# A change to a kernel

A Trainium2 kernel in raw Bass. Each change is traced through the code before it is run; then its result is given, and at the end why.

## The inputs

From the reference program:

~~~python
D_MODEL = 2048
BATCH = 1
SEQ = 512
DEPTH = 1
GRID_W = 64
CTX_LEN = 256
HEAD_DIM = 128
A_Q_HEADS = 6
A_KV_HEADS = 2
B_Q_HEADS = 6
B_KV_HEADS = 2
CONV_CH = D_MODEL - (A_Q_HEADS + B_Q_HEADS) * HEAD_DIM
CONV_WIDTH = 3
WINDOW = 128
Q_BLOCK = 128
ROPE_BASE = 10000.0
ROPE_PAIRS = HEAD_DIM // 4
NORM_EPS = 1e-6
NEG_INF = -1e30
ATTN_SCALE = HEAD_DIM ** -0.5
FFN_HIDDEN = ((8 * D_MODEL + 3 * 256 - 1) // (3 * 256)) * 256
KV_W_A = A_KV_HEADS * HEAD_DIM
KV_W_B = B_KV_HEADS * HEAD_DIM
OFF_AK = 0
OFF_AV = OFF_AK + KV_W_A
OFF_BK = OFF_AV + KV_W_A
OFF_BV = OFF_BK + KV_W_B
KV_COLS = OFF_BV + KV_W_B
OFF_AQ = KV_COLS
OFF_BQ = OFF_AQ + A_Q_HEADS * HEAD_DIM
OFF_CONV = OFF_BQ + B_Q_HEADS * HEAD_DIM
IN_COLS = OFF_CONV + 3 * CONV_CH
N_MOD = 6
kernel_name = "hybrid_parallel_groups_dit_block"
_drawn_inputs = setup_inputs
def setup_inputs(seed: int = 0) -> dict:
    key = jax.random.key(seed)
    ks = jax.random.split(key, 20)
    f32 = jnp.float32
    D, F, L = D_MODEL, FFN_HIDDEN, DEPTH
    def nrm(k, shape, scale):
        return jax.random.normal(k, shape, f32) * scale
    return {
        "x": nrm(ks[0], (BATCH, SEQ, D), 1.0),
        "c": nrm(ks[1], (BATCH, D), 1.0),
        "ctx": nrm(ks[2], (BATCH, CTX_LEN, D), 1.0),
        "c_ctx": nrm(ks[3], (D,), 1.0),
        "w_ada": nrm(ks[4], (L, D, N_MOD * D), D ** -0.5),
        "b_ada": nrm(ks[5], (L, N_MOD * D), 0.01),
        "g_mix_pre": 1.0 + nrm(ks[6], (L, D), 0.02),
        "g_mix_post": 1.0 + nrm(ks[7], (L, D), 0.02),
        "g_ffn_pre": 1.0 + nrm(ks[8], (L, D), 0.02),
        "g_ffn_post": 1.0 + nrm(ks[9], (L, D), 0.02),
        "w_in": nrm(ks[10], (L, D, IN_COLS), D ** -0.5),
        "q_norm": 1.0 + nrm(ks[11], (L, HEAD_DIM), 0.02),
        "k_norm": 1.0 + nrm(ks[12], (L, HEAD_DIM), 0.02),
        "sink": nrm(ks[13], (L, B_Q_HEADS), 1.0),
        "conv_w": nrm(ks[14], (L, CONV_WIDTH, CONV_CH), CONV_WIDTH ** -0.5),
        "w_out": nrm(ks[15], (L, D, D), D ** -0.5),
        "w_gate": nrm(ks[16], (L, D, F), D ** -0.5),
        "w_up": nrm(ks[17], (L, D, F), D ** -0.5),
        "w_down": nrm(ks[18], (L, F, D), F ** -0.5),
    }
def setup_inputs(seed=0):
    import zlib
    import numpy as np
    out = dict(_drawn_inputs(seed))
    spreads = {}
    factors = {'b_ada': 3.278,
     'g_mix_pre': 3.392,
     'g_mix_post': 4.75,
     'g_ffn_pre': 4.723,
     'g_ffn_post': 58.927,
     'q_norm': 35.022,
     'k_norm': 102.883,
     'sink': 8.0}
    for name, (base, spread) in spreads.items():
        noise = np.random.default_rng([zlib.crc32(name.encode()), seed]).standard_normal(out[name].shape)
        drawn = base * np.exp(spread * noise) if base else spread * noise
        out[name] = __import__('jax').numpy.asarray(drawn.astype(out[name].dtype))
    for name, factor in factors.items():
        out[name] = (out[name] * factor).astype(out[name].dtype)
    return out
~~~

## The kernel

This version passes the check below. Parts that the changes do not touch are left out, as marked.

~~~python
from contextlib import ExitStack
import concourse.bass as bass
from concourse import mybir
ALU = mybir.AluOpType
ACT = mybir.ActivationFunctionType
AX = mybir.AxisListType
F32 = mybir.dt.float32
F32R = mybir.dt.float32r
P = 128
D = 2048
KC = D // P
SEQ = 512
CTX = 256
TOK = SEQ + CTX
NQB = SEQ // P
HEADS = 12
A_HEADS = 6
GROUP = 3
FFN = 5632
# ... lines 20 to 22 left out
UCOLS = 256
UCH = 4
UNIT = UCH * UCOLS
RING = 4
ADA0_UNITS = 64
IN_JOBS = 16
OUT_JOBS = 8
GROUPS = FFN // (4 * P)
GROUP_UNITS = 24
U_IN = ADA0_UNITS
U_OUT = U_IN + 4 * IN_JOBS
U_FFN = U_OUT + 4 * OUT_JOBS
U_END = U_FFN + GROUPS * GROUP_UNITS
# ... lines 36 to 42 stand in the diff
R_QKV = R_C + 32768
R_STAGE = R_QKV + 49152
R_WHI = R_STAGE + 16384
R_WLO = R_WHI + 16384
# ... lines 47 to 50 left out
    return v % 2, ADA0_UNITS // 4 + v // 2 + 1
def ada_steps(u):
    if u < U_Q:
# ... lines 54 to 60 stand in the diff
    h, n = divmod(i, NQB)
    if h < A_HEADS:
        return 0, SEQ
    lo, hi = max(n - 1, 0), min(n + 2, NQB)
    return P * lo, P * (hi - lo)
def hybrid_block(nc, a, out):
    ctx = ExitStack()
    def sb(name, shape, at, dt=F32):
        return nc.alloc_sbuf_tensor_at(name, shape, dt, offset=at)
    def sem(name):
        return ctx.enter_context(nc.semaphore(name))
    with ctx:
        PS = ctx.enter_context(nc.psum_tensor("PS", [P, 8, 512], F32))
        psf = PS[:, :, :].rearrange("p b n -> p (b n)")
        xtok = sb("xtok", [P, 6, D], R_H)
        junk = sb("junk", [P, D], R_H + 49152)
        row4 = sb("row4", [4, 1024], R_H + 57344)
# ... lines 78 to 85 stand in the diff
        qsq = sb("qsq", [P, 2, SEQ], R_C + 4096)
        qsw = sb("qsw", [P, 2, SEQ], R_C + 8192)
        gpre = sb("gpre", [P, 4, SEQ], R_C)
        gpost = sb("gpost", [P, 4, SEQ], R_C + 8192)
# ... lines 90 to 103 stand in the diff
        stage = sb("stage", [P, RING, UNIT], R_STAGE)
        whi = sb("whi", [P, RING, UNIT], R_WHI, F32R)
        wlo = sb("wlo", [P, RING, UNIT], R_WLO, F32R)
        rows = sb("rows", [P, 2, P], R_ACC)
        acc = sb("acc", [P, 1024], R_ACC)
        sg = sb("sg", [P, 2, SEQ], R_ACC)
        at = [R_SMALL]
        def small(name, shape, dt=F32):
            n = 4
            for s in shape[1:]:
                n *= s
            t = sb(name, shape, at[0], dt)
            at[0] += (n + 31) // 32 * 32
            return t
        ident = small("ident", [P, P])
        ones = small("ones", [P, P])
# ... lines 120 to 126 left out
        sil = small("sil", [P, 32])
        silp = small("silp", [P, 64 + 124], F32R)
        msum = small("msum", [P, 32, 4])
        modc = small("modc", [P, 96])
        modx = small("modx", [P, 32])
# ... lines 132 to 137 stand in the diff
        rsum = small("rsum", [P, 48])
        rinv = small("rinv", [P, 48])
        esink = small("esink", [P, 48])
# ... lines 141 to 143 left out
        g_mix_pre, g_mix_post = colB[:, 0:16], colB[:, 16:32]
# ... lines 145 to 149 left out
        v_in = a["w_in"].rearrange("(k p) n -> p k n", p=P)
        v_out = a["w_out"].rearrange("(k p) n -> p k n", p=P)
        v_gate = a["w_gate"].rearrange("(k p) n -> p k n", p=P)
# ... lines 153 to 158 stand in the diff
        x2_in = sem("x2_in")
        stage_in = [sem(f"stage_in{s}") for s in range(RING)]
        ada_in = [sem(f"ada_in{s}") for s in range(2)]
# ... lines 162 to 167 left out
        lo_ready = sem("lo_ready")
        unit_used = sem("unit_used")
# ... lines 170 to 176 left out
        mods = sem("mods")
# ... lines 178 to 182 left out
        mod_add = sem("mod_add")
        bank_act = sem("bank_act")
        bank_dve = sem("bank_dve")
# ... lines 186 to 198 left out
        p_done = sem("p_done")
        es_done = sem("es_done")
        pn_done = sem("pn_done")
        pt_turned = sem("pt_turned")
        pt_lat = sem("pt_lat")
        pt_ctx = sem("pt_ctx")
# ... lines 205 to 218 stand in the diff
        gate_done = sem("gate_done")
        hid_done = sem("hid_done")
        hid_hi = sem("hid_hi")
        hid_lo = sem("hid_lo")
        facc_done = sem("facc_done")
# ... lines 224 to 234 stand in the diff
        def _(sp):
            def w_load(slot, src):
                sp.dma_start(stage[:, slot, :].rearrange("p (k n) -> p k n", k=UCH), src).then_inc(stage_in[slot], 16)
            for b in range(4):
                for k in range(KC):
                    u = 16 * b + k
                    if u >= RING:
                        sp.wait_ge(lo_ready, u - RING + 1)
                    sp.dma_start(stage[:, u % RING, :], v_ada[:, k, 1024 * b:1024 * b + 1024])\
                        .then_inc(stage_in[u % RING], 16)
            for q in range(2):
                sp.wait_ge(lo_ready, U_IN - 3 + q)
                w_load(q, v_in[:, 4 * q:4 * q + 4, 0:UCOLS])
            for q in (2, 3):
                sp.wait_ge(lo_ready, U_IN + q - 1)
                w_load(q % 2, v_in[:, 4 * q:4 * q + 4, 0:UCOLS])
            with sp.Fori(1, IN_JOBS) as j:
                for q in range(4):
                    sp.wait_ge(lo_ready, U_IN - 1 + q + 4 * j)
                    w_load(q % 2, v_in[:, 4 * q:4 * q + 4, bass.ds(j * UCOLS, UCOLS)])
# ... lines 255 to 261 stand in the diff
                r = 0
                for pair in range(2):
                    for w in (v_gate, v_up):
                        for q in range(4):
                            sp.wait_ge(lo_ready, U_FFN - 3 + r + GROUP_UNITS * g)
                            w_load(r % RING, w[:, 4 * q:4 * q + 4, bass.ds(512 * g + UCOLS * pair, UCOLS)])
                            r += 1
                for d in range(8):
                    sp.wait_ge(lo_ready, U_FFN - 3 + r + GROUP_UNITS * g)
                    w_load(r % RING, v_down[:, bass.ds(4 * g, 4), UCOLS * d:UCOLS * d + UCOLS])
# ... lines 272 to 283 stand in the diff
            nc.gpsimd.memset(silp[:, :].bitcast(F32), 0.0).then_inc(setup, 1)
            pool.wait_ge(lo_ready, ADA0_UNITS)
            for k in range(KC):
# ... lines 287 to 289 left out
            with pool.Fori(1, 8) as b:
                for k in range(KC):
# ... lines 292 to 297 stand in the diff
                return nc.scalar.activation(dst, src, ACT.Copy)
            def split_hi(u, slot, count):
                act.wait_ge(stage_in[slot], 16 * count)
                act.wait_ge(unit_used, u - RING + 1)
                copy_(whi[:, u % RING, :], stage[:, slot, :]).then_inc(hi_ready, 1)
            def sqrt_(use, dst, src):
                act.wait_ge(rms, RSQRT_STEPS * use + 1)
                nc.scalar.activation(dst, src, ACT.Sqrt).then_inc(rms, 1)
            ld = lambda dst, src: act.dma_start(dst, src).then_inc(const_in, 16)
# ... lines 307 to 323 left out
            for t in range(6):
                src = a["x"][P * t:P * t + P, :] if t < 4 else a["ctx"][P * (t - 4):P * (t - 4) + P, :]
# ... lines 326 to 441 left out
            def exp_item(i):
# ... lines 443 to 451 left out
                nc.scalar.activation(prob[i % 3][:, 512 - w:TOK], psf[:, s0 + 512 - w:s0 + TOK], ACT.Exp,
                                     bias=nb[:, i:i + 1], scale=sc, accum_out=rsum[:, i:i + 1]).then_inc(p_done, 1)
                if h >= A_HEADS:
                    nc.scalar.activation(esink[:, i:i + 1], sinkc[:, h - A_HEADS:h - A_HEADS + 1], ACT.Exp,
                                         bias=nb[:, i:i + 1]).then_inc(es_done, 1)
# ... lines 457 to 464 left out
            def keep_o_hi(h):
                act.wait_ge(o_done, h + 1)
                copy_(hhi[:, h, :], PS[:, 6 + h % 2, :]).then_inc(o_hi, 1)
# ... lines 468 to 473 left out
                    keep_o_hi(i // 4 - 1)
            keep_o_hi(HEADS - 1)
# ... lines 476 to 487 stand in the diff
                    split_hi(u, *slot_in(u))
                else:
# ... lines 490 to 508 stand in the diff
                        act.wait_ge(unit_used, U_FFN + 1 + r + GROUP_UNITS * g)
                        act.wait_ge(hid_lo, 4 * g + 2 * half)
                        for s in range(2):
                            nc.scalar.activation(sg[:, s, :], PS[:, s, :], ACT.Silu).then_inc(gate_done, 1)
                    def upper(half):
                        for s in range(2):
                            act.wait_ge(hid_done, 4 * g + 2 * half + s + 1)
                            copy_(hidhi[:, 2 * half + s, :], sg[:, s, :]).then_inc(hid_hi, 1)
                    if r in (3, 11):
# ... lines 518 to 523 stand in the diff
                        copy_(whi[:, r % RING, :], stage[:, r % RING, :]).then_inc(hi_ready, 1)
# ... lines 525 to 543 stand in the diff
            def link(ins):
                own[0] += 1
                ins.then_inc(dchain, 1)
                dve.wait_ge(dchain, own[0])
            def split_lo(u, slot):
                dve.wait_ge(hi_ready, u + 1)
                nc.vector.tensor_tensor(wlo[:, u % RING, :], stage[:, slot, :], whi[:, u % RING, :].bitcast(F32),
                                        ALU.subtract).then_inc(lo_ready, 1)
            def rsqrt_head(use, dst, sums, n):
                nc.vector.tensor_scalar(dst, sums, 1.0 / n, EPS, ALU.mult, ALU.add).then_inc(rms, 1)
            def rsqrt_tail(use, mean, root, tmp):
                n = RSQRT_STEPS * use + 2
                steps = (
                    lambda: nc.vector.reciprocal(root, root),
                    lambda: nc.vector.tensor_tensor(tmp, root, root, ALU.mult),
                    lambda: nc.vector.tensor_tensor(tmp, tmp, mean, ALU.mult),
                    lambda: nc.vector.tensor_scalar(tmp, tmp, -0.5, 1.5, ALU.mult, ALU.add),
                    lambda: nc.vector.tensor_tensor(root, root, tmp, ALU.mult),
                )
                for step in steps:
                    dve.wait_ge(rms, n)
                    step().then_inc(rms, 1)
                    n += 1
                dve.wait_ge(rms, n)
# ... lines 568 to 623 left out
            def ada_step():
                n = seen[0]
                b, k = divmod(n, KC)
                seen[0] += 1
                w = stage[:, 2 + n % 2, :]
                if k == 0 and b:
                    mod_block(b - 1)
                dve.wait_ge(ada_in[n % 2], 16 * (n // 2 + 1))
                if n:
                    dve.wait_ge(ada_used, n)
                if k == 0:
                    nc.vector.tensor_scalar(acc[:], w, sil[:, k:k + 1], None, ALU.mult).then_inc(ada_used, 1)
# ... lines 636 to 638 left out
            def mod_block(b):
                dve.wait_ge(ada_sum, b + 1)
                nc.vector.tensor_tensor(modc[:, 32 + 8 * b:40 + 8 * b], PS[:, 6, 0:8],
                                        bA[:, 32 + 8 * b:40 + 8 * b], ALU.add).then_inc(mod_add, 1)
# ... lines 643 to 701 left out
            for u in range(U_IN + 4, U_OUT + 4):
# ... lines 703 to 735 left out
                    conv(1)
                if e == U_Q + 48:
                    z_job(11)
                for _ in range(ada_steps(u)):
                    ada_step()
                split_lo(u, slot_in(u)[0])
            conv(2)
            conv(3)
            for c in range(4):
                dve.wait_ge(o_hi, c + 1)
                dve.wait_ge(conv_y, c + 1)
                nc.vector.tensor_tensor(hlo[:, 12 + c, :], gpre[:, c, :], hhi[:, 12 + c, :].bitcast(F32),
                                        ALU.subtract).then_inc(o_lo, 1)
# ... lines 749 to 787 left out
            def keep_o_lo(h):
                dve.wait_ge(o_hi, 4 + h + 1)
                nc.vector.tensor_tensor(hlo[:, h, :], PS[:, 6 + h % 2, :], hhi[:, h, :].bitcast(F32), ALU.subtract)\
                    .then_inc(o_lo, 1)
            for i in range(4 * HEADS + LAG):
                if i < 4 * HEADS:
                    row_max(i)
                if 1 <= i <= 4 * HEADS:
                    normalise(i - 1)
                if i >= LAG:
                    keep_pt(i - LAG)
# ... lines 799 to 875 stand in the diff
                        half = r // 8
                        dve.wait_ge(unit_used, U_FFN + 1 + r + GROUP_UNITS * g)
                        for s in range(2):
                            dve.wait_ge(gate_done, 4 * g + 2 * half + s + 1)
                            nc.vector.tensor_tensor(sg[:, s, :], PS[:, 2 + s, :], sg[:, s, :], ALU.mult)\
                                .then_inc(hid_done, 1)
                        for s in range(2):
                            dve.wait_ge(hid_hi, 4 * g + 2 * half + s + 1)
                            nc.vector.tensor_tensor(hidlo[:, 2 * half + s, :], sg[:, s, :],
                                                    hidhi[:, 2 * half + s, :].bitcast(F32), ALU.subtract)\
                                .then_inc(hid_lo, 1)
                    if r >= 16:
                        d = r - 16
                        dve.wait_ge(unit_used, U_FFN + 1 + r + GROUP_UNITS * g)
                        for s in range(2):
                            y = facc[:, 2 * d + s, :]
                            nc.vector.tensor_tensor(y, PS[:, 2 * (d % 2) + s, :], y, ALU.add)\
# ... lines 893 to 898 stand in the diff
                                                whi[:, r % RING, :].bitcast(F32), ALU.subtract).then_inc(lo_ready, 1)
            with dve.Fori(0, GROUPS - 1) as g:
                ffn(g, False)
# ... lines 902 to 922 stand in the diff
            def three(dst, w, x, start, stop):
                (w_hi, w_lo), (x_hi, x_lo) = w, x
                mm(dst, w_hi, x_hi, start=start, stop=False)
                mm(dst, w_hi, x_lo, start=False, stop=False)
                return mm(dst, w_lo, x_hi, start=False, stop=stop)
# ... lines 928 to 934 left out
            def turn_rows(b):
                pe.wait_ge(row_kept, b + 1)
                for q in range(8):
                    n = 4 * (8 * b + q)
                    last = nc.tensor.transpose(PS[:, 6, n:n + 4], row4[:, P * q:P * q + P], ident[0:4, 0:4])
# ... lines 940 to 966 left out
            def ada_reduce(b):
                pe.wait_ge(ada_used, 16 * b + 16)
                pe.wait_ge(mod_add, b)
                for q in range(8):
                    last = mm(PS[:, 6, q:q + 1], acc[:, P * q:P * q + P], ones[:, 0:1], start=True, stop=True)
                last.then_inc(ada_sum, 1)
# ... lines 973 to 992 left out
            def v_units(b):
                for q in range(4):
                    u = U_IN + 8 * b + 4 + q
                    pe.wait_ge(lo_ready, u + 1)
                    for i in range(UCH):
# ... lines 998 to 1000 left out
                        for t in range(6):
# ... lines 1002 to 1005 left out
                            last = three(PS[:, 3 + t // 2, UCOLS * (t % 2):UCOLS * (t % 2) + UCOLS], x, w,
# ... lines 1007 to 1015 left out
            def banks_empty(n_act, n_dve):
                pe.wait_ge(bank_act, n_act)
                pe.wait_ge(bank_dve, n_dve)
# ... lines 1019 to 1023 left out
            v_units(1)
            banks_empty(8, 4)
            def product(banks, slot, q, first, last_, x=(hhi, hlo), chunk_ready=None):
# ... lines 1027 to 1033 stand in the diff
                return last
            def q_sum(j):
                pe.wait_ge(qsq_made, 2 * j + 2)
                for s in range(2):
                    for n in range(NQB):
                        c = NQB * (2 * j + s) + n
                        last = mm(PS[:, 7, c:c + 1], qsq[:, s, P * n:P * n + P], ones[:, 0:1], start=True, stop=True)
                last.then_inc(qsum, 1)
# ... lines 1042 to 1071 left out
            def turn(i):
# ... lines 1073 to 1080 left out
                for k in range(2):
                    last = nc.tensor.transpose(PS[:, 5, P * k:P * k + P], prob[i % 3][:, 512 + P * k:640 + P * k], ident[:])
                last.then_inc(pt_turned, 1)
            def values(h):
# ... lines 1085 to 1087 left out
                if h == 0:
                    pe.wait_ge(mod_add, 6)
                if h >= 2:
                    pe.wait_ge(o_lo, 4 + h - 1)
                o = PS[:, 6 + h % 2, :]
                mm(o, vv[:, 4, P * kv:P * kv + P], pt[:, h % 2, 4, :], start=True, stop=False)
                mm(o, vv[:, 5, P * kv:P * kv + P], pt[:, h % 2, 5, :], start=False, stop=False)
                for k in range(4):
                    q0, q1 = (0, SEQ) if h < A_HEADS else (P * max(k - 1, 0), P * min(k + 2, NQB))
# ... lines 1097 to 1176 stand in the diff
    inv = np.power(10000.0, -np.arange(pairs) / pairs).astype(np.float32)
    t = np.arange(SEQ)
    place = (t // grid_w, t % grid_w)
# ... lines 1180 to 1211 left out
~~~

## The check

Each version is built for the chip and then run in the instruction-level simulator with its race detector on. The run must end, and the outputs must be finite and agree with the reference within bounds. A version can fail by a data race, a semaphore race, a deadlock, NaN or inf, wrong values, a read of memory that it has not written, or a refusal by the build. The simulator fills memory that was never written with NaN and refuses most reads of bytes that still belong to an earlier tile. The race detector takes semaphore waits and drains, with what follows from them, as order. Queue order serves between TensorE's matmuls and transposes, except in the row-tile case below; on another engine it does not order a compute instruction's write after an earlier compute instruction's read, whatever the distance. It also counts as data races, when nothing orders them, two engines on one PSUM bank and 32-partition quadrant, reads included; two matmuls from different row tiles of one tiling mode into one bank and quadrant; and two Pool instructions in which different Q7 cores both read or both write the same 16 partitions, the cores being counted from each operand's start partition. A wait on an engine's compute instruction covers its earlier compute instructions. Most reads of SBUF or PSUM bytes last written under another tensor's name are refused, padding included.

## Change 1, to the kernel above

~~~diff
--- before.py
+++ after.py
@@ -36,7 +36,7 @@
 U_Q = U_IN + 16
 RSQRT_STEPS = 7
 LAG = 2
-H2_BUF = (6, 7, 1)
+OUT_ORDER = (3, 0, 1, 2)
 BASE = 16512
 R_H = BASE
 R_C = R_H + 65536
@@ -54,7 +54,9 @@
         return (3, 3, 2)[(u - U_IN - RING) % 3]
     if u < U_OUT:
         return (2, 1, 1, 1, 2, 1, 1, 1, 2, 1, 1, 2)[(u - U_Q) % 12]
-    return int(u < U_FFN)
+    if U_OUT + 5 <= u < U_OUT + 29:
+        return (2, 1, 1)[(u - U_OUT - 5) % 3]
+    return 0
 def ffn_fills(slot):
     return ADA0_UNITS // 4 + (2 * (IN_JOBS + OUT_JOBS) if slot < 2 else 0)
 def key_window(i):
@@ -78,8 +80,8 @@
         hhi = sb("hhi", [P, KC, SEQ], R_H, F32R)
         hlo = sb("hlo", [P, KC, SEQ], R_H + 32768, F32R)
         tsq = sb("tsq", [P, 2, SEQ], R_H)
-        tst = sb("tst", [P, 4, SEQ], R_H + 4096)
-        ostage = sb("ostage", [P, 2, NQB, 512], R_H + 16384)
+        fsum = sb("fsum", [P, SEQ], R_H + 4096)
+        otok = sb("otok", [P, NQB, D], R_H + 32768)
         chi = sb("chi", [P, KC, CTX], R_C, F32R)
         clo = sb("clo", [P, KC, CTX], R_C + 16384, F32R)
         qraw = sb("qraw", [P, 2, SEQ], R_C)
@@ -90,14 +92,16 @@
         zpad = sb("zpad", [P, 4, SEQ + 2], R_C + 16384)
         pt = sb("pt", [P, 2, 6, SEQ], R_C)
         prob = [sb(f"prob{n}", [P, TOK], R_C + 24576 + 3072 * n) for n in range(2)]
-        yT = sb("yT", [P, KC, SEQ], R_C)
+        ytok = sb("ytok", [P, NQB, D], R_C)
         xT = sb("xT", [P, KC, TOK], R_QKV)
         qT = sb("qT", [P, HEADS, SEQ], R_QKV)
         kT = sb("kT", [P, 4, TOK], R_QKV + 24576)
         vv = sb("vv", [P, 6, 512], R_QKV + 36864)
         ktmp = sb("ktmp", [P, 8, TOK], R_QKV)
         xtok2 = sb("xtok2", [P, NQB, D], R_QKV)
-        jst = sb("jst", [P, 8, SEQ], R_QKV + 32768)
+        grow = sb("grow", [P, D], R_QKV + 32768)
+        h2t = sb("h2t", [P, 3, SEQ], R_QKV + 32768)
+        diag = sb("diag", [P, KC, P], R_QKV + 40960)
         facc = sb("facc", [P, KC, SEQ], R_QKV)
         hidhi = sb("hidhi", [P, 4, SEQ], R_QKV + 32768, F32R)
         hidlo = sb("hidlo", [P, 4, SEQ], R_QKV + 40960, F32R)
@@ -132,6 +136,9 @@
         gain = small("gain", [P, 5, KC])
         xss = small("xss", [P, 4, 6])
         qss = small("qss", [P, 4, 24])
+        yss = small("yss", [P, NQB, OUT_JOBS])
+        tss = small("tss", [P, 3, 4, NQB])
+        ysq = small("ysq", [P, UCOLS])
         sinkc = small("sinkc", [P, A_HEADS])
         mx = small("mx", [P, 48])
         nb = small("nb", [P, 48])
@@ -153,6 +160,7 @@
         v_up = a["w_up"].rearrange("(k p) n -> p k n", p=P)
         v_down = a["w_down"].rearrange("(k p) n -> p k n", p=P)
         o_tok = out.rearrange("(t p) n -> p t n", p=P)
+        facc_tok = facc[:, :, :].rearrange("p (c t) n -> p c t n", c=4)
         const_in = sem("const_in")
         mask_in = sem("mask_in")
         x_in = [sem(f"x_in{t}") for t in range(6)]
@@ -205,14 +213,16 @@
         o_done = sem("o_done")
         o_hi = sem("o_hi")
         o_lo = sem("o_lo")
+        g_diag = sem("g_diag")
+        g_row = sem("g_row")
+        g_kept = sem("g_kept")
         y_sq = sem("y_sq")
-        y_sqsum = sem("y_sqsum")
-        y_stat = sem("y_stat")
-        x2_turned = sem("x2_turned")
-        x1_u = sem("x1_u")
+        y_gated = sem("y_gated")
         x1_done = sem("x1_done")
         x1_sq = sem("x1_sq")
-        x1_sum = sem("x1_sum")
+        x1_diag = sem("x1_diag")
+        facc_zero = sem("facc_zero")
+        h2_turned = sem("h2_turned")
         h2_t = sem("h2_t")
         h2_hi = sem("h2_hi")
         h2_lo = sem("h2_lo")
@@ -224,11 +234,12 @@
         f_sq = sem("f_sq")
         f_sqsum = sem("f_sqsum")
         f_stat = sem("f_stat")
-        f_out = sem("f_out")
-        o_turned = sem("o_turned")
-        o_act = sem("o_act")
-        o_dve = sem("o_dve")
-        stored = [sem(f"stored{s}") for s in range(2)]
+        f_scaled = sem("f_scaled")
+        f_turned = sem("f_turned")
+        f_kept_act = sem("f_kept_act")
+        f_kept_dve = sem("f_kept_dve")
+        o_made = sem("o_made")
+        stored = sem("stored")
         block = ctx.enter_context(nc.Block())
         N_CONST = 3 + 4 + 4 + 3 + 4
         @block.sync
@@ -255,7 +266,8 @@
             with sp.Fori(0, OUT_JOBS) as j:
                 for q in range(4):
                     sp.wait_ge(lo_ready, U_OUT - 1 + q + 4 * j)
-                    w_load(q % 2, v_out[:, 4 * q:4 * q + 4, bass.ds(j * UCOLS, UCOLS)])
+                    k = UCH * OUT_ORDER[q]
+                    w_load(q % 2, v_out[:, k:k + UCH, bass.ds(j * UCOLS, UCOLS)])
             sp.wait_ge(lo_ready, U_FFN)
             sp.wait_ge(ada_used, 128)
             def ffn_loads(g):
@@ -272,12 +284,10 @@
                     r += 1
             with sp.Fori(0, GROUPS) as g:
                 ffn_loads(g)
-            for c in range(4):
-                sp.wait_ge(o_act, 2 * c + 2)
-                sp.wait_ge(o_dve, 2 * c + 2)
-                sp.dma_start(o_tok[:, :, 512 * c:512 * c + 512], ostage[:, c % 2]).then_inc(stored[c % 2], 16)
-            sp.wait_ge(stored[0], 32)
-            sp.wait_ge(stored[1], 32)
+            for t in range(NQB):
+                sp.wait_ge(o_made, 2 * t + 2)
+                sp.dma_start(o_tok[:, t, :], otok[:, t, :]).then_inc(stored, 16)
+            sp.wait_ge(stored, 16 * NQB)
         @block.gpsimd
         def _(pool):
             nc.gpsimd.memset(ones[:], 1.0).then_inc(setup, 1)
@@ -292,6 +302,8 @@
                     pool.wait_ge(ada_used, k - 1 + 16 * b)
                     pool.dma_start(stage[:, 2 + k % 2, :], v_ada[:, k, bass.ds(4096 + 1024 * b, 1024)])\
                         .then_inc(ada_in[k % 2], 16)
+            pool.wait_ge(x1_done, NQB)
+            nc.gpsimd.memset(facc[:, :, :].rearrange("p c n -> p (c n)"), 0.0).then_inc(facc_zero, 1)
         @block.scalar
         def _(act):
             def copy_(dst, src):
@@ -476,12 +488,15 @@
             for t in range(NQB):
                 act.dma_start(xtok2[:, t, :], a["x"][P * t:P * t + P, :]).then_inc(x2_in, 16)
             def y_squares(j):
-                for s in range(2):
-                    n = 2 * j + s
-                    act.wait_ge(bank_dve, 4 + n + 1)
-                    if n >= 2:
-                        act.wait_ge(y_sqsum, n - 1)
-                    nc.scalar.activation(jst[:, s, :], yT[:, n, :], ACT.Square).then_inc(y_sq, 1)
+                for t in range(NQB):
+                    act.wait_ge(bank_dve, 4 + 2 * j + t // 2 + 1)
+                    if j or t:
+                        act.wait_ge(y_sq, NQB * j + t)
+                    nc.scalar.activation(ysq[:], ytok[:, t, UCOLS * j:UCOLS * j + UCOLS], ACT.Square,
+                                         accum_out=yss[:, t, j:j + 1]).then_inc(y_sq, 1)
+            def keep_gate_row(c):
+                act.wait_ge(g_row, c + 1)
+                copy_(grow[:, 512 * c:512 * c + 512], PS[:, 6 + c % 2, :]).then_inc(g_kept, 1)
             for u in range(U_OUT + 4, U_FFN + 4):
                 e = u - 3
                 if u < U_FFN:
@@ -490,19 +505,41 @@
                     act.wait_ge(stage_in[u - U_FFN], 16 * (ffn_fills(u - U_FFN) + 1))
                     act.wait_ge(unit_used, e)
                     copy_(whi[:, u % RING, :], stage[:, u - U_FFN, :]).then_inc(hi_ready, 1)
+                if e in (U_OUT + 3, U_OUT + 4):
+                    keep_gate_row(2 * (e - U_OUT - 3))
+                    keep_gate_row(2 * (e - U_OUT - 3) + 1)
                 if (e - U_OUT) % 4 == 0:
                     y_squares((e - U_OUT) // 4 - 1)
-            sqrt_(4, jst[:, 4, :], jst[:, 3, :])
+            sqrt_(4, tss[:, 0, 2, :], tss[:, 0, 1, :])
+            for t in range(NQB):
+                act.wait_ge(x1_done, t + 1)
+                if t:
+                    act.wait_ge(x1_sq, t)
+                nc.scalar.activation(junk[:], ytok[:, t, :], ACT.Square, accum_out=tss[:, 1, 0, t:t + 1])\
+                    .then_inc(x1_sq, 1)
+            sqrt_(5, tss[:, 1, 2, :], tss[:, 1, 1, :])
             for j in range(KC):
-                act.wait_ge(x1_done, j + 1)
-                if j >= 2:
-                    act.wait_ge(x1_sum, j - 1)
-                nc.scalar.activation(jst[:, j % 2, :], yT[:, j, :], ACT.Square).then_inc(x1_sq, 1)
-            sqrt_(5, jst[:, 4, :], jst[:, 3, :])
-            for j in range(KC):
+                act.wait_ge(h2_turned, j + 1)
+                if j >= 3:
+                    act.wait_ge(h2_lo, j - 2)
+                nc.scalar.activation(h2t[:, j % 3, :], PS[:, 4 + j % 2, :], ACT.Identity, bias=modc[:, 48 + j:49 + j],
+                                     scale=gain[:, 3, j:j + 1]).then_inc(h2_t, 1)
                 act.wait_ge(h2_t, j + 1)
-                nc.scalar.activation(hhi[:, j, :], jst[:, H2_BUF[j % 3], :], ACT.Identity, bias=modc[:, 48 + j:49 + j])\
-                    .then_inc(h2_hi, 1)
+                copy_(hhi[:, j, :], h2t[:, j % 3, :]).then_inc(h2_hi, 1)
+            def squares(d):
+                act.wait_ge(unit_used, U_END - 8)
+                for j in (2 * d, 2 * d + 1):
+                    act.wait_ge(facc_done, 16 * (GROUPS - 1) + j + 1)
+                    if j >= 2:
+                        act.wait_ge(f_sqsum, j - 1)
+                    nc.scalar.activation(tsq[:, j % 2, :], facc[:, j, :], ACT.Square).then_inc(f_sq, 1)
+                    act.wait_ge(f_sq, j + 1)
+                    nc.scalar.activation(facc[:, j, :], facc[:, j, :], ACT.Copy, scale=gain[:, 4, j:j + 1])\
+                        .then_inc(f_scaled, 1)
+            def keep_f(c):
+                act.wait_ge(f_turned, c + 1)
+                for t in range(2):
+                    copy_(facc_tok[:, c, t, :], PS[:, 4 + t, :]).then_inc(f_kept_act, 1)
             def ffn(g, last):
                 for r in range(GROUP_UNITS):
                     def silu(half):
@@ -518,6 +555,10 @@
                         silu(r // 8)
                     if r in (7, 15):
                         upper(r // 8)
+                    if last and r >= 16:
+                        squares(r - 16)
+                        if r in (18, 20, 22):
+                            keep_f(r // 2 - 9)
                     if not (last and r >= GROUP_UNITS - RING):
                         act.wait_ge(stage_in[r % RING], 16 * (ffn_fills(r % RING) + r // RING + 2) + 96 * g)
                         act.wait_ge(unit_used, U_FFN + 1 + r + GROUP_UNITS * g)
@@ -525,19 +566,7 @@
             with act.Fori(0, GROUPS - 1) as g:
                 ffn(g, False)
             ffn(GROUPS - 1, True)
-            act.wait_ge(unit_used, U_END - 8)
-            for j in range(KC):
-                act.wait_ge(facc_done, 16 * GROUPS + j + 1)
-                if j >= 2:
-                    act.wait_ge(f_sqsum, j - 1)
-                nc.scalar.activation(tsq[:, j % 2, :], facc[:, j, :], ACT.Square).then_inc(f_sq, 1)
-            sqrt_(6, tst[:, 1, :], tst[:, 0, :])
-            for c in range(4):
-                act.wait_ge(o_turned, c + 1)
-                if c >= 2:
-                    act.wait_ge(stored[c % 2], 16)
-                for t in range(2):
-                    copy_(ostage[:, c % 2, t, :], PS[:, 4 * (c % 2) + t, :]).then_inc(o_act, 1)
+            sqrt_(6, tss[:, 2, 2, :], tss[:, 2, 1, :])
         @block.vector
         def _(dve):
             own = [0]
@@ -799,77 +828,76 @@
                 if i % 4 == 0 and i > 4:
                     keep_o_lo(i // 4 - 2)
             keep_o_lo(HEADS - 1)
+            def gate_diag():
+                dve.wait_ge(mod_add, 2)
+                nc.vector.tensor_tensor(gain[:, 2, :], modc[:, 32:48], g_mix_post, ALU.mult).then_inc(mods, 1)
+                dve.wait_ge(mods, 5)
+                for k in range(KC):
+                    ins = nc.vector.tensor_scalar(diag[:, k, :], ident[:], gain[:, 2, k:k + 1], None, ALU.mult)
+                    if k % 4 == 3:
+                        ins.then_inc(g_diag, 1)
             def y_job(j):
                 dve.wait_ge(unit_used, U_OUT + 4 * j + 4)
                 for s in range(2):
-                    nc.vector.tensor_copy(yT[:, 2 * j + s, :], PS[:, 2 * (j % 2) + s, :]).then_inc(bank_dve, 1)
-            def y_sums(j):
-                for s in range(2):
-                    n = 2 * j + s
-                    dve.wait_ge(y_sq, n + 1)
-                    if n == 0:
-                        nc.vector.tensor_copy(jst[:, 2, :], jst[:, 0, :]).then_inc(y_sqsum, 1)
-                    else:
-                        dve.wait_ge(y_sqsum, n)
-                        nc.vector.tensor_tensor(jst[:, 2, :], jst[:, 2, :], jst[:, s, :], ALU.add)\
-                            .then_inc(y_sqsum, 1)
+                    nc.vector.tensor_copy(ytok[:, 2 * s:2 * s + 2, UCOLS * j:UCOLS * j + UCOLS],
+                                          PS[:, 2 * (j % 3) + s, :].rearrange("p (t n) -> p t n", t=2))\
+                        .then_inc(bank_dve, 1)
+            def y_gate(j):
+                dve.wait_ge(y_sq, NQB * j + NQB)
+                dve.wait_ge(g_kept, j // 2 + 1)
+                y = ytok[:, :, UCOLS * j:UCOLS * j + UCOLS]
+                g = grow[:, UCOLS * j:UCOLS * j + UCOLS].unsqueeze(1).broadcast_to([P, NQB, UCOLS])
+                nc.vector.tensor_tensor(y, y, g, ALU.mult).then_inc(y_gated, 1)
+            gate_diag()
             for u in range(U_OUT + 4, U_FFN + 4):
                 e = u - 3
                 if (e - U_OUT) % 4 == 0:
                     y_job((e - U_OUT) // 4 - 1)
-                if (e - U_OUT) % 4 == 1 and e > U_OUT + 4:
-                    y_sums((e - U_OUT) // 4 - 1)
+                if (e - U_OUT) % 4 == 2 and e > U_OUT + 4:
+                    y_gate((e - U_OUT) // 4 - 1)
                 for _ in range(ada_steps(u)):
                     ada_step()
+                if u == U_OUT + 29:
+                    mod_block(7)
                 split_lo(u, slot_in(u)[0] if u < U_FFN else u - U_FFN)
-            y_sums(OUT_JOBS - 1)
-            mod_block(7)
             dve.wait_ge(mod_add, 8)
-            nc.vector.tensor_tensor(gain[:, 2, :], modc[:, 32:48], g_mix_post, ALU.mult).then_inc(mods, 1)
             nc.vector.scalar_tensor_tensor(gain[:, 3, :], modc[:, 64:80], 1.0, g_ffn_pre, ALU.add, ALU.mult)\
                 .then_inc(mods, 1)
             nc.vector.tensor_tensor(gain[:, 4, :], modc[:, 80:96], g_ffn_post, ALU.mult).then_inc(mods, 1)
-            dve.wait_ge(mods, 7)
-            dve.wait_ge(y_stat, 1)
-            rsqrt_head(4, jst[:, 3, :], PS[:, 6, :], D)
-            rsqrt_tail(4, jst[:, 3, :], jst[:, 4, :], jst[:, 5, :])
-            for j in range(KC + 1):
-                if j < KC:
-                    if j >= 2:
-                        dve.wait_ge(x1_done, j - 1)
-                    nc.vector.scalar_tensor_tensor(jst[:, 6 + j % 2, :], yT[:, j, :], gain[:, 2, j:j + 1],
-                                                   jst[:, 4, :], ALU.mult, ALU.mult).then_inc(x1_u, 1)
-                if j:
-                    dve.wait_ge(x1_u, j)
-                    dve.wait_ge(x2_turned, j)
-                    nc.vector.tensor_tensor(yT[:, j - 1, :], PS[:, 4 + (j - 1) % 2, :], jst[:, 6 + (j - 1) % 2, :],
-                                            ALU.add).then_inc(x1_done, 1)
-            dve.wait_ge(x1_sum, KC)
-            rsqrt_head(5, jst[:, 3, :], PS[:, 7, :], D)
+            y_gate(OUT_JOBS - 1)
+            link(nc.vector.tensor_reduce(tss[:, 0, 0, :], yss[:, :, :], AX.X, ALU.add))
+            rsqrt_head(4, tss[:, 0, 1, :], tss[:, 0, 0, :], D)
+            rsqrt_tail(4, tss[:, 0, 1, :], tss[:, 0, 2, :], tss[:, 0, 3, :])
+            dve.wait_ge(y_gated, OUT_JOBS)
+            dve.wait_ge(x2_in, 16 * NQB)
+            for t in range(NQB):
+                nc.vector.scalar_tensor_tensor(ytok[:, t, :], ytok[:, t, :], tss[:, 0, 2, t:t + 1], xtok2[:, t, :],
+                                               ALU.mult, ALU.add).then_inc(x1_done, 1)
+            dve.wait_ge(x1_sq, NQB)
+            rsqrt_head(5, tss[:, 1, 1, :], tss[:, 1, 0, :], D)
+            rsqrt_tail(5, tss[:, 1, 1, :], tss[:, 1, 2, :], tss[:, 1, 3, :])
+            for t in range(NQB):
+                nc.vector.tensor_scalar(diag[:, t, :], ident[:], tss[:, 1, 2, t:t + 1], None, ALU.mult)\
+                    .then_inc(x1_diag, 1)
             for j in range(KC):
-                nc.vector.memset(facc[:, j, :], 0.0).then_inc(facc_done, 1)
-            rsqrt_tail(5, jst[:, 3, :], jst[:, 4, :], jst[:, 5, :])
-            for j in range(KC + 1):
-                if j < KC:
-                    if j >= 3:
-                        dve.wait_ge(h2_lo, j - 2)
-                    nc.vector.scalar_tensor_tensor(jst[:, H2_BUF[j % 3], :], yT[:, j, :], gain[:, 3, j:j + 1],
-                                                   jst[:, 4, :], ALU.mult, ALU.mult).then_inc(h2_t, 1)
-                if j:
-                    dve.wait_ge(h2_hi, j)
-                    nc.vector.scalar_tensor_tensor(hlo[:, j - 1, :], jst[:, H2_BUF[(j - 1) % 3], :],
-                                                   modc[:, 47 + j:48 + j], hhi[:, j - 1, :].bitcast(F32),
-                                                   ALU.add, ALU.subtract).then_inc(h2_lo, 1)
+                dve.wait_ge(h2_hi, j + 1)
+                nc.vector.tensor_tensor(hlo[:, j, :], h2t[:, j % 3, :], hhi[:, j, :].bitcast(F32), ALU.subtract)\
+                    .then_inc(h2_lo, 1)
+            dve.wait_ge(facc_zero, 1)
             def f_sums(d):
                 for s in range(2):
                     n = 2 * d + s
                     dve.wait_ge(f_sq, n + 1)
                     if n == 0:
-                        nc.vector.tensor_copy(tst[:, 3, :], tsq[:, 0, :]).then_inc(f_sqsum, 1)
+                        nc.vector.tensor_copy(fsum[:], tsq[:, 0, :]).then_inc(f_sqsum, 1)
                     else:
                         dve.wait_ge(f_sqsum, n)
-                        nc.vector.tensor_tensor(tst[:, 3, :], tst[:, 3, :], tsq[:, s, :], ALU.add)\
+                        nc.vector.tensor_tensor(fsum[:], fsum[:], tsq[:, s, :], ALU.add)\
                             .then_inc(f_sqsum, 1)
+            def keep_f(c):
+                dve.wait_ge(f_turned, c + 1)
+                for t in (2, 3):
+                    nc.vector.tensor_copy(facc_tok[:, c, t, :], PS[:, 4 + t, :]).then_inc(f_kept_dve, 1)
             def ffn(g, last):
                 for r in range(GROUP_UNITS):
                     if r in (7, 15):
@@ -893,6 +921,8 @@
                                 .then_inc(facc_done, 1)
                         if last and d:
                             f_sums(d - 1)
+                        if last and d in (2, 4, 6):
+                            keep_f(d // 2 - 1)
                     if not (last and r >= GROUP_UNITS - RING):
                         dve.wait_ge(hi_ready, U_FFN + RING + 1 + r + GROUP_UNITS * g)
                         nc.vector.tensor_tensor(wlo[:, r % RING, :], stage[:, r % RING, :],
@@ -902,21 +932,20 @@
             ffn(GROUPS - 1, True)
             f_sums(7)
             dve.wait_ge(f_stat, 1)
-            rsqrt_head(6, tst[:, 0, :], PS[:, 4, :], D)
-            rsqrt_tail(6, tst[:, 0, :], tst[:, 1, :], tst[:, 2, :])
-            def keep_out(c):
-                dve.wait_ge(o_turned, c + 1)
-                if c >= 2:
-                    dve.wait_ge(stored[c % 2], 16)
-                for t in (2, 3):
-                    nc.vector.tensor_copy(ostage[:, c % 2, t, :], PS[:, 4 * (c % 2) + t, :]).then_inc(o_dve, 1)
-            for j in range(KC):
-                link(nc.vector.scalar_tensor_tensor(facc[:, j, :], facc[:, j, :], gain[:, 4, j:j + 1], tst[:, 1, :],
-                                                    ALU.mult, ALU.mult))
-                nc.vector.tensor_tensor(facc[:, j, :], facc[:, j, :], yT[:, j, :], ALU.add).then_inc(f_out, 1)
-                if j % 4 == 1 and j > 4:
-                    keep_out(j // 4 - 1)
-            keep_out(3)
+            rsqrt_head(6, tss[:, 2, 1, :], PS[:, 0, 0:NQB], D)
+            rsqrt_tail(6, tss[:, 2, 1, :], tss[:, 2, 2, :], tss[:, 2, 3, :])
+            dve.wait_ge(f_kept_act, 6)
+            dve.wait_ge(f_kept_dve, 6)
+            dve.wait_ge(f_turned, 4)
+            for t in range(NQB):
+                r1 = tss[:, 2, 2, t:t + 1]
+                x1 = ytok[:, t, :]
+                nc.vector.scalar_tensor_tensor(otok[:, t, 0:1536].rearrange("p (c n) -> p c n", c=3),
+                                               facc_tok[:, 0:3, t, :], r1,
+                                               x1[:, 0:1536].rearrange("p (c n) -> p c n", c=3),
+                                               ALU.mult, ALU.add).then_inc(o_made, 1)
+                nc.vector.scalar_tensor_tensor(otok[:, t, 1536:D], PS[:, 4 + t, :], r1, x1[:, 1536:D],
+                                               ALU.mult, ALU.add).then_inc(o_made, 1)
         @block.tensor
         def _(pe):
             mm = nc.tensor.matmul
@@ -1027,7 +1056,7 @@
                 for i in range(UCH):
                     k = UCH * q + i
                     if chunk_ready:
-                        chunk_ready(i)
+                        chunk_ready(k)
                     for s in range(2):
                         last = three(PS[:, banks + s, :], wt(slot, i, s), (x[0][:, k, :], x[1][:, k, :]),
                                      first and i == 0, last_ and i == UCH - 1)
@@ -1097,80 +1126,120 @@
                     last = mm(o[:, q0:q1], vv[:, k, P * kv:P * kv + P], pt[:, h % 2, k, q0:q1], start=False,
                               stop=(k == 3))
                 last.then_inc(o_done, 1)
+            def out_unit(banks, q):
+                k0 = UCH * OUT_ORDER[q]
+                for i in range(UCH):
+                    k = k0 + i
+                    w = (whi[:, q, UCOLS * i:UCOLS * i + UCOLS], wlo[:, q, UCOLS * i:UCOLS * i + UCOLS])
+                    for t in range(NQB):
+                        o = (hhi[:, k, P * t:P * t + P], hlo[:, k, P * t:P * t + P])
+                        last = three(PS[:, banks + t // 2, UCOLS * (t % 2):UCOLS * (t % 2) + UCOLS], o, w,
+                                     (q, i, t % 2) == (0, 0, 0), (q, i, t % 2) == (3, UCH - 1, 1))
+                last.then_inc(unit_used, 1)
+            def first_out_unit(q, chunks):
+                pe.wait_ge(lo_ready, U_OUT + 1 + q)
+                pe.wait_ge(o_lo, chunks)
+                out_unit(0, q)
+            def gate_row(c):
+                pe.wait_ge(g_diag, c + 1)
+                if c >= 2:
+                    pe.wait_ge(g_kept, c - 1)
+                for i in range(4):
+                    last = mm(PS[:, 6 + c % 2, P * i:P * i + P], ones[:], diag[:, 4 * c + i, :], start=True, stop=True)
+                last.then_inc(g_row, 1)
             for i in range(4 * HEADS + LAG):
                 if i < 4 * HEADS:
                     scores(i)
                 if i % 4 == 2 and i > 4:
                     values(i // 4 - 1)
+                if i == 4 * HEADS + 1:
+                    pe.wait_ge(p_done, 4 * HEADS)
+                    first_out_unit(0, 4)
                 if i >= LAG:
                     turn(i - LAG)
+            first_out_unit(1, 4 + 4)
             values(HEADS - 1)
-            pe.wait_ge(o_lo, 4 + HEADS)
-            pe.wait_ge(p_done, 4 * HEADS)
-            with pe.Fori(0, 2) as i4:
-                for r in range(4):
-                    pe.wait_ge(bank_dve, 2 + 2 * r + 8 * i4)
+            first_out_unit(2, 4 + 8)
+            gate_row(0)
+            gate_row(1)
+            first_out_unit(3, 4 + HEADS)
+            gate_row(2)
+            gate_row(3)
+            pe.wait_ge(g_kept, 4)
+            pe.wait_ge(pt_lat, 4 * HEADS)
+            pe.wait_ge(pt_ctx, 4 * HEADS)
+            with pe.Fori(0, 2) as i3:
+                for r in range(3):
+                    if r == 2:
+                        pe.wait_ge(bank_dve, 4 + 2 + 6 * i3)
                     for q in range(4):
-                        n = 4 * r + q
-                        pe.wait_ge(lo_ready, U_OUT + 1 + n + 16 * i4)
-                        product(2 * (r % 2), n % RING, q, q == 0, q == 3).then_inc(unit_used, 1)
-                        if n == 13:
-                            ada_reduce(6 + i4)
-            def turn_x(j):
+                        pe.wait_ge(lo_ready, U_OUT + 5 + 4 * r + q + 12 * i3)
+                        out_unit(2 * ((r + 1) % 3), q)
+                    if r == 2:
+                        ada_reduce(6 + i3)
+            for q in range(4):
+                pe.wait_ge(lo_ready, U_FFN - 3 + q)
+                out_unit(2, q)
+            def turn_x1(j):
                 if j >= 2:
-                    pe.wait_ge(x1_done, j - 1)
+                    pe.wait_ge(h2_t, j - 1)
                 for t in range(NQB):
-                    last = nc.tensor.transpose(PS[:, 4 + j % 2, P * t:P * t + P], xtok2[:, t, P * j:P * j + P], ident[:])
-                last.then_inc(x2_turned, 1)
-            pe.wait_ge(x2_in, 64)
-            turn_x(0)
-            turn_x(1)
-            pe.wait_ge(y_sqsum, KC)
-            pe.wait_ge(mod_add, 8)
-            mm(PS[:, 6, :], ones[:], jst[:, 2, :], start=True, stop=True).then_inc(y_stat, 1)
-            for j in range(KC):
+                    last = mm(PS[:, 4 + j % 2, P * t:P * t + P], ytok[:, t, P * j:P * j + P], diag[:, t, :],
+                              start=True, stop=True)
+                last.then_inc(h2_turned, 1)
+            def h2_chunk(j):
                 if j + 2 < KC:
-                    turn_x(j + 2)
-                pe.wait_ge(x1_sq, j + 1)
-                mm(PS[:, 7, :], ones[:], jst[:, j % 2, :], start=(j == 0), stop=(j == KC - 1)).then_inc(x1_sum, 1)
-            def ffn(g):
+                    turn_x1(j + 2)
+                pe.wait_ge(h2_lo, j + 1)
+            pe.wait_ge(x1_diag, NQB)
+            turn_x1(0)
+            turn_x1(1)
+            def turn_f(c):
+                pe.wait_ge(f_scaled, 4 * c + 4)
+                if c:
+                    pe.wait_ge(f_kept_act, 2 * c)
+                    pe.wait_ge(f_kept_dve, 2 * c)
+                for t in range(NQB):
+                    for i in range(4):
+                        last = nc.tensor.transpose(PS[:, 4 + t, P * i:P * i + P],
+                                                   facc[:, 4 * c + i, P * t:P * t + P], ident[:])
+                last.then_inc(f_turned, 1)
+            def ffn(g, first=False, last=False):
                 r = 0
                 for job in range(4):
                     if job < 2:
-                        pe.wait_ge(facc_done, 14 + 2 * job + 16 * g)
+                        if not first:
+                            pe.wait_ge(facc_done, 16 * g - 2 + 2 * job)
                     elif job == 2:
                         pe.wait_ge(gate_done, 2 + 4 * g)
                     else:
                         pe.wait_ge(hid_done, 2 + 4 * g)
                     for q in range(4):
                         pe.wait_ge(lo_ready, U_FFN + 1 + r + GROUP_UNITS * g)
-                        if job == 0:
-                            pe.wait_ge(h2_lo, UCH * q + UCH)
-                        product(2 * (job % 2), r % RING, q, q == 0, q == 3).then_inc(unit_used, 1)
+                        product(2 * (job % 2), r % RING, q, q == 0, q == 3, (hhi, hlo),
+                                h2_chunk if first and job == 0 else None).then_inc(unit_used, 1)
                         r += 1
                 for d in range(8):
                     if d == 0:
                         pe.wait_ge(gate_done, 4 + 4 * g)
                     elif d >= 2:
-                        pe.wait_ge(facc_done, 16 + 2 * (d - 1) + 16 * g)
+                        pe.wait_ge(facc_done, 2 * (d - 1) + 16 * g)
                     pe.wait_ge(lo_ready, U_FFN + 1 + r + GROUP_UNITS * g)
                     product(2 * (d % 2), r % RING, 0, True, True, (hidhi, hidlo),
                             (lambda i: pe.wait_ge(hid_lo, 1 + i + 4 * g)) if d == 0 else None).then_inc(unit_used, 1)
                     r += 1
-            with pe.Fori(0, GROUPS) as g:
+                    if last and d in (2, 4, 6):
+                        turn_f(d // 2 - 1)
+            pe.wait_ge(bank_dve, 4 + 2 * OUT_JOBS)
+            ffn(0, first=True)
+            with pe.Fori(1, GROUPS - 1) as g:
                 ffn(g)
+            ffn(GROUPS - 1, last=True)
+            turn_f(3)
             pe.wait_ge(f_sqsum, KC)
-            mm(PS[:, 4, :], ones[:], tst[:, 3, :], start=True, stop=True).then_inc(f_stat, 1)
-            for c in range(4):
-                pe.wait_ge(f_out, 4 * c + 4)
-                if c >= 2:
-                    pe.wait_ge(o_act, 2 * (c - 1))
-                    pe.wait_ge(o_dve, 2 * (c - 1))
-                for t in range(NQB):
-                    for i in range(4):
-                        last = nc.tensor.transpose(PS[:, 4 * (c % 2) + t, P * i:P * i + P],
-                                                   facc[:, 4 * c + i, P * t:P * t + P], ident[:])
-                last.then_inc(o_turned, 1)
+            for t in range(NQB):
+                last = mm(PS[:, 0, t:t + 1], fsum[:, P * t:P * t + P], ones[:, 0:1], start=True, stop=True)
+            last.then_inc(f_stat, 1)
 def shape_constants():
     import numpy as np
     grid_w, pairs = 64, P // 4
~~~

### Trace

1. Hunks in order.
- Constants: `H2_BUF` becomes `OUT_ORDER = (3, 0, 1, 2)`.
- `ada_steps`: `int(u < U_FFN)` becomes `(2, 1, 1)` over `U_OUT + 5 <= u < U_OUT + 29`, else 0.
- Buffers: `fsum`, `otok`, `ytok`, `grow`, `h2t`, `diag`, `yss`, `tss`, `ysq` replace `tst`, `ostage`, `yT`, `jst`.
- Semaphores are renamed and added.
- SP: w_out chunks load in `OUT_ORDER`; stores go per token tile.
- Pool: memset of `facc` after `x1_done`.
- ACT: token-major squares, gate rows, h2 affine, FFN squares folded into the last group.
- DVE: `gate_diag`, `y_job`, `y_gate`, x1, `keep_f`, output.
- PE: `out_unit` during attention, `gate_row`, `turn_x1`, `turn_f`.

2. Space. `yss` is 128 B, `tss` 192 B, `ysq` 1024 B: 1344 B more in the small region. `R_SMALL` and several small tiles are left out, so no total can be formed. `otok` is 32768 B at R_H + 32768 and ends at R_C. `ytok` is 32768 B at R_C and ends at R_QKV. `grow` is 8192 B and `diag` starts at R_QKV + 40960, ending at R_STAGE. These fit their regions.

3. Ada step counts. The first loop is `for u in range(U_IN + 4, U_OUT + 4)`. For u = U_IN+4..U_IN+15 there are 12 trips of (3, 3, 2), giving 32 steps. For u = U_Q..U_OUT-1 there are 48 trips; the 12-cycle sums to 16, giving 64. So 96 steps are done when u reaches U_OUT. The old rule gave one each for U_OUT..U_FFN-1, 32 more. The new rule gives 24 trips of (2, 1, 1), also 32. The total is 128 both ways, which matches `sp.wait_ge(ada_used, 128)`.

4. The total agrees, but does the timing of the steps matter to a waiter? `ada_step` has `if k == 0 and b: mod_block(b - 1)`, so `mod_block(5)` runs at n = 96. In the old code n = 96 fell at u = U_OUT, still inside the first loop, because u = U_OUT..U_OUT+3 took steps 96..99 there. In the new code u = U_OUT..U_OUT+4 return 0. Step 96 first comes at u = U_OUT + 5, in the second loop `for u in range(U_OUT + 4, U_FFN + 4)`, which the DVE stream places after the attention loop and `keep_o_lo(HEADS - 1)`.

5. Who waits for that block? `mod_block` ends `.then_inc(mod_add, 1)`. Blocks 0..4 are called at n = 16, 32, 48, 64, 80, so mod_add is 5 when the first loop ends. The unchanged PE code in `values` reads `if h == 0: pe.wait_ge(mod_add, 6)`. That wait protects bank 6, since `mod_block` reads `PS[:, 6, 0:8]`, which `ada_reduce` wrote, and `values(0)` writes `PS[:, 6 + h % 2, :]`. No hunk alters it.

6. The PE loop by hand. For i = 0..5 there are `scores(i)` and `turn(i - 2)`. At i = 6, `i % 4 == 2 and i > 4` holds, so after `scores(6)` it runs `values(0)`, which waits for mod_add 6 with the value 5. PE issues nothing more.

7. Can DVE still get to n = 96? Its attention loop runs `row_max(i)`, `normalise(i - 1)`, `keep_pt(i - LAG)`; at i = 8, `keep_o_lo(0)` begins `dve.wait_ge(o_hi, 5)`. ACT raises o_hi past 4 in `keep_o_hi(0)`, which begins `act.wait_ge(o_done, 1)`. Only `last.then_inc(o_done, 1)` at the end of `values` supplies that. So DVE needs o_hi, ACT needs o_done, PE needs mod_add, and mod_add needs DVE beyond its attention loop. The cycle is closed whatever the timing; the bodies of `row_max` and the others can only stop DVE earlier.

8. Could a left-out line call `mod_block(5)`? The printed `ada_step` calls it unconditionally at n = 96, so in the passing kernel a further call would add a second increment and take the same sum into modc again. The printed calls give exactly blocks 0..6 from `ada_step` and 7 explicitly. Lines 703 to 735 and 749 to 787 are not shown, but nothing printed suggests a duplicate. The new explicit call is only `mod_block(7)` at u == U_OUT + 29.

9. Would PE supply the earlier part? `ada_reduce(5)` needs ada_used 96, reached before u = U_OUT, so ada_sum 6 is attainable if its call is among the left-out lines. It does not help, as the missing increment is DVE's.

10. `gate_diag`, after attention: `dve.wait_ge(mod_add, 2)` holds at 5. `mods` goes from 4 to 5 with gain 2, and the `mods` 5 wait fits. `diag` overlays `vv`, whose last reader `values(11)` precedes o_hi 16, on which `keep_o_lo(11)` waits. This place is sound.

11. Out units. `first_out_unit(0, 4)` at i = 49 takes chunks 12..15, kept by the conv increments of o_lo; banks 0 and 1 are free after `p_done` 48. `y_job(0)` waits for unit_used U_OUT + 4, after `values(11)`, so `ytok` may overwrite `pt` and `prob`. The three bank pairs come from `2 * ((r + 1) % 3)` = 2, 4, 0, matching `2 * (j % 3)` for j = 1, 2, 3.

12. x1 and h2. `junk` lies on hlo chunks 8..11; the DVE writes of `hlo` come after `dve.wait_ge(x1_sq, NQB)`. `h2t` overlays `grow`; ACT writes it after h2_turned, hence after x1_diag, which follows the last `y_gate` read. The Pool memset of `facc` waits for x1_done 4, after the last read of `xtok2`.

13. FFN tail. `facc_done` loses the 16 memset increments, and the waits drop by 16: `2 * (d - 1) + 16 * g` for PE, `16 * (GROUPS - 1) + j + 1` for ACT. `turn_f(c)` reads facc chunks 4c..4c+3, and `keep_f` writes the same chunks after f_turned c + 1. `otok` overlays `hlo`, and its writer waits for f_turned 4. These close.

14. Legality. GpSimd touches only SBUF in its memset. The PSUM-sourced `scalar_tensor_tensor` has one PSUM tensor input, within the PSUM page's limit in the Trainium skill. A build refusal is not indicated by the printed lines.

15. Weighing. The stop at `values(0)` is met in the attention phase, before nearly all the new code runs, and on every schedule: mod_add stays at 5 while PE waits for 6, and DVE waits on PE through ACT. The remaining doubts are the small-region total and a hidden `mod_block(5)`. The forecast is a deadlock.

Verdict before the run: it deadlocks (chance of passing: 4 in 100).

### Result

The version deadlocked.

~~~text
DeadlockException: Deadlock detected!
simulate(): machine quiescent with 42 timeline(s) still parked — deadlock:
  core 0 I-11061: parked on SemWait { wait: SyncWait { sync_type: semaphore, id: 121, ant_name: Some("lo_ready"), wait_mode: sem_ge_reg, wait_value: None, wait_reg: Some("SP_tmp_312") }, receive_overhead_ns: 0 }
  core 0 I-11083: parked on SemWait { wait: SyncWait { sync_type: semaphore, id: 134, ant_name: Some("ada_used"), wait_mode: sem_ge_reg, wait_value: None, wait_reg: Some("Pool_tmp_570") }, receive_overhead_ns: 8 }
  core 0 I-1432: parked on SemWait { wait: SyncWait { sync_type: semaphore, id: 155, ant_name: Some("pt_turned"), wait_mode: sem_ge_imm, wait_value: Some(5), wait_reg: None }, receive_overhead_ns: 8 }
  core 0 I-3370: parked on SemWait { wait: SyncWait { sync_type: semaphore, id: 155, ant_name: Some("pt_turned"), wait_mode: sem_ge_imm, wait_value: Some(5), wait_reg: None }, receive_overhead_ns: 7 }
[cut]
~~~

## Trying a fix

Steps 4 to 7 found it. `values(0)` stops PE on `mod_add` 6 before `turn(4)`, so `pt_turned` never reaches the 5 on which both `I-1432` and `I-3370` wait. Step 96, which runs `mod_block(5)`, must return to `u == U_OUT`; the printed message is cut.

~~~diff
--- before.py
+++ after.py
@@ -55,6 +55,8 @@
     if u < U_OUT:
         return (2, 1, 1, 1, 2, 1, 1, 1, 2, 1, 1, 2)[(u - U_Q) % 12]
+    if u == U_OUT:
+        return 1
     if U_OUT + 5 <= u < U_OUT + 29:
-        return (2, 1, 1)[(u - U_OUT - 5) % 3]
+        return (2, 1, 1)[(u - U_OUT - 5) % 3] - (u == U_OUT + 5)
     return 0
 def ffn_fills(slot):
~~~

Step 96 again runs at `u == U_OUT`, as in the passing kernel, so `mod_add` is 6 before attention. One step fewer at `U_OUT + 5` keeps the total at 128 and every later count unchanged, with `mod_block(7)` still at `U_OUT + 29`. The tile `acc` holds a partial sum across attention, as before. The main risk is a fault in the unrun output and FFN code, such as the in-place `ACT.Copy` with a tensor scale. Chance of passing: 82 in 100.

The patched version passed the check.

The run confirms that the deadlock is gone and that no second fault shows in the output and FFN code; it was not made on a chip. The patch cures the fault. Before the run it was said that step 96 "must return to `u == U_OUT`"; that is too strict. `mod_block(5)` before the DVE's attention loop is enough for the wait, and by the code a trip of the first loop up to `U_OUT + 3` would give that too. The patch gives up one small part of the change: step 96 again stands before attention, while the other 31 steps stay in the new window. The in-place `ACT.Copy` with a tensor scale passed in the same run, but no run tested that hunk alone.

## Why change 1 failed

The deciding rule is in the code: a wait whose increment lies behind it in a cycle never ends. What protected these lines before the change was `int(u < U_FFN)`, which put step 96, and with it `mod_block(5)`, at `u == U_OUT` inside the first loop, ahead of attention. A chip would hang too (not run); the Trainium skill's page "Debugging Trainium Hangs" names unsatisfiable semaphore waits.

The trace in hindsight. The forecast was right, for the right cause. Steps 4 to 7 decided it.

Step 6 is false where it says "For i = 0..5 there are `scores(i)` and `turn(i - 2)`": `if i >= LAG` makes turns run only for i = 2 to 5, four in all.

Step 7's allowance that other bodies may stop DVE earlier fits the message. Step 8's doubt about a hidden `mod_block(5)` is settled by the deadlock. The patched version's pass settles step 2's open small-region total for the check. Step 9 leaned on a left-out `ada_reduce(5)` call and step 10 on a starting `mods` of 4; the pass agrees with both. The trace named no second fault, and the patched version showed none.

To carry over. When a change reschedules steps, even if their total stays equal, recount at which trip each embedded semaphore increment now falls, and check that no wait, on whichever engine, needs it before that trip can be reached.
